# A change to a kernel

A Trainium2 kernel in Tile. Each change is traced through the code before it is run; then its result is given, and at the end why.

## The inputs

From the reference program:

~~~python
D_MODEL = 1024
BATCH = 1
SEQ = 1024
DEPTH = 1
HEAD_DIM = 64
ATTN_HEADS = 8
ATTN_WIDTH = ATTN_HEADS * HEAD_DIM
ROPE_DIM = HEAD_DIM // 4
ROPE_THETA = 500000.0
DILATED_PATTERNS = ((128, 1), (512, 4), (2048, 16))
HG_HEADS = 4
HG_EXPAND = 128
HG_VDIM = 128
HG_KDIM = HG_HEADS * HG_EXPAND
HG_WIDTH = HG_HEADS * HG_VDIM
HG_CHUNK = 64
MIX_WIDTH = ATTN_WIDTH + HG_WIDTH
IN_SIZES = (ATTN_WIDTH, ATTN_WIDTH, ATTN_WIDTH, HG_KDIM, HG_KDIM, HG_WIDTH, HG_WIDTH)
IN_COLS = sum(IN_SIZES)
D_FF = 2816
EPS = 1e-6
NEG_INF = -1e30
kernel_name = 'hymba_longnet_hgrn2_macaron_block'
_drawn_inputs = setup_inputs
def setup_inputs(seed: int = 0) -> dict:
    key = jax.random.key(seed)
    ks = jax.random.split(key, 20)
    f32 = jnp.float32
    def nrm(k, shape, fan_in):
        return jax.random.normal(k, shape, f32) * (fan_in ** -0.5)
    def gain(k, shape):
        return 1.0 + 0.02 * jax.random.normal(k, shape, f32)
    return {
        'x': jax.random.normal(ks[0], (BATCH, SEQ, D_MODEL), f32),
        'ffn1_norm': gain(ks[1], (DEPTH, D_MODEL)),
        'ffn1_w1': nrm(ks[2], (DEPTH, D_MODEL, D_FF), D_MODEL),
        'ffn1_w3': nrm(ks[3], (DEPTH, D_MODEL, D_FF), D_MODEL),
        'ffn1_w2': nrm(ks[4], (DEPTH, D_FF, D_MODEL), D_FF),
        'mix_norm': gain(ks[5], (DEPTH, D_MODEL)),
        'w_in': nrm(ks[6], (DEPTH, D_MODEL, IN_COLS), D_MODEL),
        'q_norm': gain(ks[7], (DEPTH, HEAD_DIM)),
        'k_norm': gain(ks[8], (DEPTH, HEAD_DIM)),
        'hg_lb_logits': 0.1 * jax.random.normal(ks[9], (DEPTH + 1, HG_KDIM), f32),
        'hg_out_norm': gain(ks[10], (DEPTH, HG_VDIM)),
        'w_out': nrm(ks[11], (DEPTH, MIX_WIDTH, D_MODEL), MIX_WIDTH),
        'ffn2_norm': gain(ks[12], (DEPTH, D_MODEL)),
        'ffn2_w1': nrm(ks[13], (DEPTH, D_MODEL, D_FF), D_MODEL),
        'ffn2_w3': nrm(ks[14], (DEPTH, D_MODEL, D_FF), D_MODEL),
        'ffn2_w2': nrm(ks[15], (DEPTH, D_FF, D_MODEL), D_FF),
    }
def setup_inputs(seed=0):
    import zlib
    import numpy as np
    out = dict(_drawn_inputs(seed))
    spreads = {}
    factors = {'ffn1_norm': 5.018,
     'mix_norm': 3.17,
     'q_norm': 8.0,
     'k_norm': 8.0,
     'hg_out_norm': 6.46,
     'ffn2_norm': 7.812}
    for name, (base, spread) in spreads.items():
        noise = np.random.default_rng([zlib.crc32(name.encode()), seed]).standard_normal(out[name].shape)
        drawn = base * np.exp(spread * noise) if base else spread * noise
        out[name] = __import__('jax').numpy.asarray(drawn.astype(out[name].dtype))
    for name, factor in factors.items():
        out[name] = (out[name] * factor).astype(out[name].dtype)
    return out
~~~

## The kernel

This version passes the check below. Parts that the changes do not touch are left out, as marked.

~~~python
from contextlib import ExitStack
import numpy as np
import concourse.bass as bass
import concourse.tile as tile
from concourse import mybir
from concourse.masks import make_identity
from concourse._compat import with_exitstack
F32 = mybir.dt.float32
F32R = mybir.dt.float32r
I32 = mybir.dt.int32
BF16 = mybir.dt.bfloat16
AF = mybir.ActivationFunctionType
ALU = mybir.AluOpType
AX = mybir.AxisListType
PSUM = bass.MemoryType.PSUM
DRAM = bass.MemoryType.DRAM
P = 128
S = 1024
D = 1024
FF = 2816
NT = S // P
KT = D // P
FT = FF // P
HD = 64
NPAIR = 4
HG = 4
SEQ = "aosacaasacabcaca"
# ... lines 28 to 34 stand in the diff
NCH = S // CH
EPS = 1e-6
BIG = 1e30
PATTERNS = ((128, 1), (512, 4), (2048, 16))
@with_exitstack
def hymba_kernel(ctx: ExitStack, tc: tile.TileContext, a, out, stop=None):
    nc = tc.nc
    mm = nc.tensor.matmul
    cst = ctx.enter_context(tc.tile_pool(name="cst", bufs=1))
    ident = cst.tile([P, P], F32, name="ident")
    make_identity(nc, ident)
    nhalf = cst.tile([P, 8], F32, name="nhalf")
    nc.vector.memset(nhalf, -0.5)
    eps_t = cst.tile([P, 1], F32, name="eps_t")
# ... lines 49 to 55 stand in the diff
        nc.scalar.copy(rhi, src)
# ... lines 57 to 72 stand in the diff
        for g in range(2):
            pt = ps.tile([P, 4, P], F32, tag=tag, name=f"pt{t}_{g}", bufs=bufs)
            for k in range(4):
                nc.tensor.transpose(pt[:, k, :], xn[:, (4 * g + k) * P:(4 * g + k + 1) * P], ident)
            res.append(pt)
        return res
    def load_gain(name, wk):
# ... lines 80 to 89 stand in the diff
            return wk.tile([P, 512], F32, tag="tmp", name=f"{n}_{t}", bufs=4)
        p1, p2 = [flat(p) for p in transposed(t, xn, ps, tag, bufs)]
        if t < 4:
            split(unit(0, 0), unit(0, 1), p1)
            split(unit(1, 0), unit(1, 1), p2)
            return
        t1, t2, t3, t4 = (tmp(f"t{i}") for i in range(4))
        nc.vector.tensor_sub(t1, p1, val(0, 0))
        nc.gpsimd.tensor_sub(t1, t1, val(0, 1))
        x12 = t3
        nc.scalar.copy(x12, p1)
        nc.vector.tensor_sub(t3, p2, x12)
        split(unit(2, 0), unit(2, 1), p2)
        nc.vector.tensor_sub(t2, p2, t1)
        split(unit(5, 0), unit(5, 1), t3, nc.gpsimd)
        split(unit(3, 0), unit(3, 1), t1, TEng(nc))
        split(unit(4, 0), unit(4, 1), t2)
        nc.gpsimd.tensor_sub(t4, val(1, 0), t2)
        nc.gpsimd.tensor_add(t4, t4, val(1, 1))
        split(unit(6, 0), unit(6, 1), t4)
    def hidden(i, cb, wa, wb, wc, ps, nraw=4):
        w13 = a[f"ffn{i + 1}_w13"]
        raws, first, gates = {}, {}, {}
        def load(fp, wi, c):
            r = wa.tile([P, KT, P], F32, tag="raw", name=f"raw{fp}_{wi}_{c}", bufs=nraw)
            nc.sync.dma_start(r, w13[2 * fp + c, wi])
            raws[fp, wi, c] = flat(r[:, 0:4, :]), flat(r[:, 4:8, :])
        def parts(src):
            w = wa.tile([P, 2, 512], F32R, tag="w", name="wparts", bufs=4)
            split(w[:, 0, :], w[:, 1, :], src)
            return w
        def product(bank, w, c, start):
# ... lines 122 to 128 stand in the diff
        def out(fp, wi, r, c, ap, res):
            if wi == 0:
                nc.scalar.activation(res, ap, AF.Silu)
                gates[fp, r, c] = res
# ... lines 133 to 139 stand in the diff
            bank = ps.tile([P, 4, P], F32, tag="y", name=f"ba{fp}_{wi}", bufs=6)
            product(bank, parts(a11), 0, True)
            c1 = half(f"c1{fp}_{wi}")
            nc.scalar.copy(c1, flat(bank))
            first[fp, wi] = bank, c1
            return a12, bank
        def early2(fp, wi, a12, bank):
            product(bank, parts(a12), 1, False)
            out(fp, wi, 0, 0, flat(bank), half(f"u{fp}", "u", 2) if wi == 0 else None)
        prepared = {}
        def prepare(fp, wi):
            load(fp, wi, 1)
            (a11, a12), (a21, a22) = raws[fp, wi, 0], raws.pop((fp, wi, 1))
            s1, s2, s3, s4 = (wc.tile([P, 512], F32, tag="s", name=f"s{j}", bufs=4) for j in range(4))
            nc.gpsimd.tensor_add(s1, a21, a22)
            nc.gpsimd.tensor_sub(s2, s1, a11)
            nc.gpsimd.tensor_sub(s3, a11, a21)
            nc.gpsimd.tensor_sub(s4, a12, s2)
            prepared[fp, wi] = a22, s1, s2, s3, s4
        def late(fp, wi, a12=None):
            if (fp, wi) not in prepared:
                prepare(fp, wi)
            bank, c1 = first.pop((fp, wi))
            a22, s1, s2, s3, s4 = prepared.pop((fp, wi))
            bb = ps.tile([P, 4, P], F32, tag="y", name=f"bb{fp}_{wi}", bufs=6)
            bc = ps.tile([P, 4, P], F32, tag="y", name=f"bc{fp}_{wi}", bufs=6)
            u2, u3 = half(f"u2{fp}_{wi}"), half(f"u3{fp}_{wi}")
            product(bb, parts(s2), 4, True)
            nc.vector.tensor_add(u2, flat(bb), c1)
            if a12 is not None:
                early2(fp, wi, *a12)
            product(bb, parts(s3), 5, False)
            nc.vector.tensor_add(u3, flat(bb), c1)
            product(bc, parts(s1), 3, True)
            nc.vector.tensor_add(u3, flat(bc), u3)
            out(fp, wi, 1, 1, u3, u3)
            product(bb, parts(a22), 6, False)
            nc.vector.tensor_add(c1, flat(bb), c1)
            out(fp, wi, 1, 0, c1, c1)
            product(bc, parts(s4), 2, False)
            nc.vector.tensor_add(u2, flat(bc), u2)
            out(fp, wi, 0, 1, u2, u2)
        begun = {}
        def ahead(steps):
            for what, fp, wi in steps:
                if what == 1:
                    begun[fp, wi] = early(fp, wi)
                elif what == 2:
                    early2(fp, wi, *begun[fp, wi])
                else:
                    prepare(fp, wi)
        def rest():
            for fp in range(FT // 2):
                for wi in range(2):
                    if (fp, wi) in begun:
                        late(fp, wi)
# ... lines 196 to 238 stand in the diff
        with tc.manual_schedule(engines=ORDERED1):
            xn = {}
            for t in range(NT + 1):
# ... lines 242 to 281 stand in the diff
    mixA = mp.tile([P, NPAIR, S], F32, name="mixA")
    mc = mx.enter_context(ExitStack())
    mp = mc.enter_context(tc.tile_pool(name="mixc", bufs=1, side="right", reuse_waits="tile"))
    gn = mp.tile([P, 4, HD], F32, name="gn")
    nc.scalar.dma_start(gn[:, 0:2, :], a["q_norm"])
    nc.scalar.dma_start(gn[:, 2:4, :], a["k_norm"])
# ... lines 288 to 301 stand in the diff
    lm = mp.tile([P, HG], F32, name="lm")
    nc.vector.tensor_tensor(lm, lg[:, 0, :], lg[:, 1, :], op=ALU.max)
    for i in range(2):
        nc.vector.tensor_sub(lg[:, i, :], lg[:, i, :], lm)
    nc.scalar.activation(lg, lg, AF.Exp)
    nc.vector.tensor_add(lm, lg[:, 0, :], lg[:, 1, :])
    nc.vector.reciprocal(lm, lm)
    nc.vector.tensor_mul(lb[:, 0, :], lg[:, 0, :], lm)
    nc.vector.tensor_scalar(lb[:, 1, :], lb[:, 0, :], -1.0, 1.0, op0=ALU.mult, op1=ALU.add)
    ww = mc.enter_context(tc.tile_pool(name="ww", bufs=1, side="right", reuse_waits="tile"))
    with ExitStack() as st:
        hp = st.enter_context(tc.tile_pool(name="hg", bufs=2, side="right", reuse_waits="tile"))
        ps = st.enter_context(tc.tile_pool(name="psh", bufs=2, space=PSUM, reuse_waits="tile"))
# ... lines 315 to 317 left out
        fst = hp.tile([P, S], F32, name="fst", bufs=1)
        nc.gpsimd.memset(fst, 0.0)
        zero = hp.tile([P, P], F32, name="zero", bufs=1)
        nc.gpsimd.memset(zero, 0.0)
        def project(j):
            u = [ps.tile([P, 512], F32, tag="pj", name=f"pj{j}_{h}", bufs=3) for h in range(2)]
            w = []
            for c in range(2):
# ... lines 326 to 336 stand in the diff
            return hp.tile([P, S], F32, tag=n, name=n, bufs=bufs)
        nat = 0
        for h in range(HG):
            uf, uq, ui, ug = (slice(0, 0),) * 4
            uf = project(4 * h)
            f = wide("f", 1)
            for c in range(2):
                nc.scalar.activation(f[:, c * 512:c * 512 + 512], uf[c], AF.Sigmoid)
            nc.vector.tensor_scalar(f, f, lb[:, 1, h:h + 1], lb[:, 0, h:h + 1], op0=ALU.mult, op1=ALU.add)
            kd = wide("kd")
            nc.vector.tensor_scalar(kd, f, -1.0, 1.0, op0=ALU.mult, op1=ALU.add)
# ... lines 348 to 351 left out
            nc.vector.tensor_tensor_scan(FP, f, fst, 0.0, op0=ALU.mult, op1=ALU.add)
# ... lines 353 to 358 left out
            nc.vector.tensor_tensor(ke.rearrange("p (n c) -> p n c", c=CH), kd.rearrange("p (n c) -> p n c", c=CH),
                                    fl.unsqueeze(2).broadcast_to([P, NCH, CH]), op=ALU.mult)
            uq = project(4 * h + 1)
            qd = wide("qd")
            for c in range(2):
                cs = slice(c * 512, c * 512 + 512)
                nc.vector.tensor_mul(qd[:, cs], uq[c], FP[:, cs])
            ui = project(4 * h + 2)
            vt = wide("vt", 1)
            for c in range(2):
                nc.scalar.copy(vt[:, c * 512:c * 512 + 512], ui[c])
            v = hp.tile([P, NT, P], F32, tag="v", name=f"v{h}")
            kt = hp.tile([P, NT, P], F32, tag="kt", name=f"kt{h}")
            for src, dst in ((vt, v), (ke, kt)):
                for g in range(2):
                    pt = ps.tile([P, 4, P], F32, tag="m", name=f"hpt{h}_{g}", bufs=3)
                    for k in range(4):
                        c = 4 * g + k
                        nc.tensor.transpose(pt[:, k, :], src[:, c * P:(c + 1) * P], ident)
                    nc.scalar.copy(dst[:, 4 * g:4 * g + 4, :], pt)
            ug = project(4 * h + 3)
            for c in range(2):
                nc.scalar.activation(mixR[:, h, c * 512:c * 512 + 512], ug[c], AF.Silu)
            state = zero
            for half in range(2):
                R = ps.tile([P, 4, P], F32, tag="R", name=f"R{h}_{half}")
                for q in range(4):
                    t = 4 * half + q
                    tsl = slice(t * P, (t + 1) * P)
                    am = attm[nat % 3]
                    nat += 1
                    pa = ps.tile([P, P], F32, tag="m", name=f"pa{h}_{t}", bufs=3)
                    mm(pa, kd[:, tsl], qd[:, tsl], start=True, stop=True)
                    nc.vector.copy_predicated(am, tril, pa)
                    mm(R[:, q, :], v[:, t, :], am, start=True, stop=False, skip_group_check=True)
                    for c in range(2):
                        n = 2 * t + c
                        csl = slice(n * CH, n * CH + CH)
                        rows = slice(c * CH, c * CH + CH)
                        mm(R[:, q, c * CH:c * CH + CH], state, qd[:, csl], start=False, stop=(c == 1),
                           skip_group_check=True)
                        if n < NCH - 1:
                            pu = ps.tile([P, P], F32, tag="m", name=f"pu{h}_{n}", bufs=3)
                            mm(pu, kt[rows, t, :], v[rows, t, :], start=True, stop=True)
                            ns = hp.tile([P, P], F32, tag="st", name=f"st{h}_{n}", bufs=3)
                            nc.vector.scalar_tensor_tensor(ns, state, fl[:, n:n + 1], pu, op0=ALU.mult, op1=ALU.add)
                            state = ns
                sq = hp.tile([P, 512], F32, tag="sq", name=f"sq{h}_{half}", bufs=1)
                nc.scalar.activation(sq, R, AF.Square)
                pss = ps.tile([P, 512], F32, tag="m", name=f"pss{h}_{half}", bufs=3)
                mm(pss, ones, sq, start=True, stop=True)
                rs = hp.tile([P, 512], F32, tag="rs", name=f"rs{h}_{half}", bufs=1)
                nc.scalar.activation(rs, pss, AF.Sqrt, scale=1.0 / P, bias=eps_t)
                nc.vector.reciprocal(rs, rs)
                nc.vector.tensor_mul(rs, R.rearrange("p a b -> p (a b)"), rs)
                m = mixR[:, h, half * 512:half * 512 + 512]
                nc.vector.scalar_tensor_tensor(m, rs, won, m, op0=ALU.mult, op1=ALU.mult)
    with ExitStack() as st:
        ap = st.enter_context(tc.tile_pool(name="at", bufs=2, side="right", reuse_waits="tile"))
        ps = st.enter_context(tc.tile_pool(name="psa", bufs=2, space=PSUM, reuse_waits="tile"))
        wt, kv, qs, prob = {}, {}, {}, {}
        def weights(pr):
            for k in range(0, KT, 2):
                raw = ww.tile([P, 2, 384], F32, tag="raw", name=f"araw{pr}_{k}", bufs=3)
                nc.sync.dma_start(raw, a["w_at"][pr, :, k:k + 2, :])
                w = ww.tile([P, 2, 2, 384], F32R, tag="w", name=f"aw{pr}_{k}", bufs=4)
# ... lines 425 to 437 stand in the diff
            if t % 4 == 0:
                kk = ap.tile([P, 2, 2, 512], F32R, tag="kk", name=f"kk{pr}_{t}", bufs=3)
                V = ap.tile([P, 4, 2, HD + 1], F32, tag="V", name=f"V{pr}_{t}", bufs=3)
                nc.gpsimd.memset(V[:, :, :, HD:HD + 1], 1.0)
                kv[pr, t // 4] = kk, V
            V = kv[pr, t // 4][1]
            sq = ap.tile([P, 256], F32, tag="sq", name=f"asq{pr}_{t}")
            nc.scalar.activation(sq, pj[:, 0:256], AF.Square)
            qk = ap.tile([P, 4, HD], F32, tag="qk", name=f"qk{pr}_{t}")
            nc.vector.tensor_tensor(qk, pj[:, 0:256].rearrange("p (g d) -> p g d", g=4), gn, op=ALU.mult)
            nc.scalar.copy(V[:, t % 4, :, 0:HD], pj[:, 256:384].rearrange("p (h d) -> p h d", h=2))
            ss = ap.tile([P, 4], F32, tag="ss", name=f"ass{pr}_{t}")
            nc.vector.tensor_reduce(out=ss, in_=sq.rearrange("p (g d) -> p g d", g=4), op=ALU.add, axis=AX.X)
            nc.vector.tensor_scalar(ss, ss, 1.0 / HD, EPS, op0=ALU.mult, op1=ALU.add)
# ... lines 452 to 460 left out
            nc.gpsimd.tensor_tensor(out=rst, in0=ss, in1=nhalf[:, 0:4], op=ALU.pow)
            qk2 = ap.tile([P, 4, 2, HD], F32, tag="qk2", name=f"qk2{pr}_{t}")
            nc.vector.tensor_tensor(qk2, qk.unsqueeze(2).broadcast_to([P, 4, 2, HD]),
                                    rst.unsqueeze(2).unsqueeze(3).broadcast_to([P, 4, 2, HD]), op=ALU.mult)
            qs[pr, t] = qk2
        def stage_b(pr, t):
            kk = kv[pr, t // 4][0]
            csl = slice((t % 4) * P, (t % 4 + 1) * P)
            qk2 = qs.pop((pr, t))
            pt = ps.tile([P, 4, P], F32, tag="tr", name=f"apt{pr}_{t}")
            for g in range(4):
                nc.tensor.transpose(pt[:, g, :], qk2[:, g, :, :].rearrange("p a d -> p (a d)"), ident)
            qHL = ap.tile([P, 2, P], F32R, tag="qHL", name=f"qHL{pr}_{t}", bufs=3)
            nc.scalar.copy(qHL, pt[:, 0:2, :])
            nc.vector.tensor_sub(qHL[HD:P], pt[HD:P, 0:2, :], qHL[HD:P].bitcast(F32))
            split(kk[:, 0, :, csl], kk[:, 1, :, csl], pt[:, 2:4, :])
            qs[pr, t] = qHL
            yield
        def stage_s(pr, t):
            qHL = qs.pop((pr, t))
            nk = (t + 1) * P
            for h in range(2):
                pr_ = ap.tile([P, S], F32, tag="p", name=f"p{pr}_{t}_{h}", bufs=4)
# ... lines 484 to 495 left out
                nc.scalar.activation(pr_[:, :nk], pr_[:, :nk], AF.Exp, bias=nm[:, 0:1], scale=-1.0)
                prob[pr, t, h] = pr_
                yield
        def stage_c(pr, t):
            pTs = []
            for h in range(2):
                pr_ = prob.pop((pr, t, h))
                pT = ap.tile([P, NT, P], F32, tag="pT", name=f"pT{pr}_{t}_{h}")
                for j0 in range(0, t + 1, 4):
                    j1 = min(t + 1, j0 + 4)
                    pp = ps.tile([P, 4, P], F32, tag="tr", name=f"pp{pr}_{t}_{h}_{j0}")
# ... lines 507 to 510 left out
                    else:
                        nc.scalar.copy(pT[:, j0:j1, :], pp[:, :j1 - j0, :])
                pTs.append(pT)
                yield
            po = ps.tile([P, 2, HD + 1], F32, tag="o", name=f"po{pr}_{t}", bufs=1)
            for h in range(2):
                for j in range(t + 1):
                    mm(po[:, h, :], pTs[h][:, j, :], kv[pr, j // 4][1][:, j % 4, h, :], start=(j == 0), stop=(j == t))
                if h == 0:
                    yield
# ... lines 521 to 523 left out
            nc.vector.tensor_tensor(ao, po[:, :, 0:HD], rc.unsqueeze(2).broadcast_to([P, 2, HD]), op=ALU.mult)
            yield
            pt = ps.tile([P, 4, P], F32, tag="tr", name=f"aot{pr}_{t}")
            nc.tensor.transpose(pt[:, 0, :], ao.rearrange("p h d -> p (h d)"), ident)
            nc.scalar.copy(mixA[:, pr, t * P:(t + 1) * P], pt[:, 0, :])
        def go(g, n=1):
            for _ in range(n):
                if g is not None:
                    next(g, None)
        steps = [(pr, t) for pr in range(NPAIR) for t in range(NT)]
        weights(0)
        gc = None
        with tc.manual_schedule(engines=ORDERED):
            for i in range(len(steps) + 4):
                old = gc
                ga = stage_a(*steps[i]) if i < len(steps) else None
                gs = stage_s(*steps[i - 2]) if 2 <= i < len(steps) + 2 else None
# ... lines 541 to 567 stand in the diff
        wa = pool("f2a", st=s4, side="right")
        s5 = ctx.enter_context(ExitStack())
        ps = pool("pso", st=s5, space=PSUM)
        ahead, rest = hidden(1, cb, wa, wb, wc, ps)
        wk = pool("n2", st=st, side="right")
        order = [4, 5, 6, 7, 0, 1, 2, 3]
        g3 = load_gain("ffn2_norm", wk)
        for n, g in enumerate(groups):
# ... lines 576 to 582 stand in the diff
                    split(wo[hf][:, 0, :], wo[hf][:, 1, :], raw[:, hf * 512:hf * 512 + 512])
                for t in g:
                    for l, j in ((0, 0), (0, 1), (1, 0)):
                        for hf in range(2):
# ... lines 587 to 618 stand in the diff
        r = [w[0].reshape(KT, P, FT, P).transpose(2, 1, 0, 3) for w in (w1, w3)]
        return c(np.stack(r, axis=1))
    def row(v):
        return c(np.broadcast_to(v.reshape(1, -1), (P, v.size)))
    win = i["w_in"][0].reshape(KT, P, 7, 4, P)
    heads = np.stack([win[:, :, s] for s in (4, 3, 5, 6)], axis=3)
    pairs = np.stack([win[:, :, s] for s in (0, 1, 2)], axis=3)
    d = {
        "x": c(i["x"].reshape(NT, P, D)),
        "ffn1_w13": w13(i["ffn1_w1"], i["ffn1_w3"]),
        "ffn2_w13": w13(i["ffn2_w1"], i["ffn2_w3"]),
        "ffn1_w2": c(i["ffn1_w2"].reshape(FT, P, D)),
        "ffn2_w2": c(i["ffn2_w2"].reshape(FT, P, D)),
        "w_hg": c(heads.transpose(2, 3, 1, 0, 4).reshape(16, P, KT, P)),
        "w_at": c(pairs.transpose(2, 1, 0, 3, 4).reshape(NPAIR, P, KT, 384)),
        "w_out": c(i["w_out"].reshape(KT, P, D)),
        "ffn1_norm": row(i["ffn1_norm"]),
        "mix_norm": row(i["mix_norm"]),
# ... lines 637 to 643 left out
    ang = (np.arange(S, dtype=np.float32)[:, None] * inv[None, :]).astype(np.float64)
    co, si = np.cos(ang), np.sin(ang)
    tab = np.stack([np.concatenate([co, co], 1), np.concatenate([-si, si], 1)], 1).astype(np.float32)
    d["rope"] = c(tab.reshape(NT, P, 2, 16).transpose(1, 0, 2, 3))
    dist = (S - P) + np.arange(P)[:, None] - np.arange(S)[None, :]
    times = sum(((dist >= 0) & (dist <= w) & (dist % dl == 0)).astype(np.int64) for w, dl in PATTERNS)
    d["maskn"] = np.where(times > 0, -np.log(np.maximum(times, 1)), BIG).astype(np.float32)
# ... lines 651 to 653 left out
def kernel(**inputs):
# ... lines 655 to 662 left out
    out = nc.dram_tensor("out_x", (NT, P, D), F32, kind="ExternalOutput").ap()
# ... lines 664 to 667 left out
~~~

## The check

Each version is built for the chip and then run in the instruction-level simulator with its race detector on. The run must end, and the outputs must be finite and agree with the reference within bounds. A version can fail by a data race, a semaphore race, a deadlock, NaN or inf, wrong values, a read of memory that it has not written, or a refusal by the build. The simulator fills memory that was never written with NaN and refuses most reads of bytes that still belong to an earlier tile. Tile gives a tile its slot at its first write; tiles of one tag take their slots in the order in which the code first writes them, while other ready work may be reordered; a deadlock over slots is found when the kernel is built. The race detector takes semaphore waits and drains, with what follows from them, as order. Queue order serves between TensorE's matmuls and transposes, except in the row-tile case below; on another engine it does not order a compute instruction's write after an earlier compute instruction's read, whatever the distance. It also counts as data races, when nothing orders them, two engines on one PSUM bank and 32-partition quadrant, reads included; two matmuls from different row tiles of one tiling mode into one bank and quadrant; and two Pool instructions in which different Q7 cores both read or both write the same 16 partitions, the cores being counted from each operand's start partition. A wait on an engine's compute instruction covers its earlier compute instructions. Most reads of SBUF or PSUM bytes last written under another tensor's name are refused, padding included.

## Change 1, to the kernel above

~~~diff
--- before.py
+++ after.py
@@ -28,7 +28,20 @@
 AHEAD1 = {5: [(1, 0, 0)], 6: [(1, 0, 1), (2, 0, 0)], 7: [(1, 1, 0), (2, 0, 1), (3, 0, 0), (1, 1, 1), (2, 1, 0), (2, 1, 1)]}
 AHEAD2 = {6: [(1, 0, 0)], 7: [(1, 0, 1), (2, 0, 0), (3, 0, 0), (2, 0, 1)]}
 TEng = lambda nc: nc.vector
-XNP = ()
+TAKE = (((0, 1), (1, 1), (2, 1)), ((0, 0), (1, 0), (2, 0), (3, 1)), ((3, 0), (4, 1), (5, 1), (4, 0), (6, 1)),
+        ((7, 1), (5, 0), (6, 0), (7, 0)))
+CHUNKS = (2, 3, 3, 3)
+PLACE = [(c, k) for c, n in enumerate(CHUNKS) for k in range(n)]
+NRAW = (4, 4)
+BPOOL = ()
+WORK = (2, 2, 1)
+EQ = 1
+TLAST = 4
+HPOOL = (0, 1)
+XADD = {(1, 1): 0, (1, 2): 1, (2, 1): 2, (2, 2): 3}
+HOFF = (200,200,200,200,1,1,1,1)
+TRP = (('y', 6),)
+ORDEREDY = {mybir.EngineType.PE, mybir.EngineType.DVE, mybir.EngineType.Activation, mybir.EngineType.Pool}
 ORDERED1 = {mybir.EngineType.PE}
 ORDERED = {mybir.EngineType.PE}
 CH = 64
@@ -49,7 +62,8 @@
     nc.vector.memset(eps_t, EPS)
     dram = ctx.enter_context(tc.tile_pool(name="dram", bufs=1, space=DRAM))
     xs = [[dram.tile([P, D], F32, name=f"xs{i}_{t}") for t in range(NT)] for i in range(2)]
-    gd = [[[dram.tile([P, 512], F32, name=f"gd{i}_{f}_{j}") for j in range(2)] for f in range(FT)] for i in range(2)]
+    gd = [[[dram.tile([P, 2, 2 * n, 256], F32, name=f"gd{i}_{c}_{j}") for j in range(2)] for c, n in enumerate(CHUNKS)]
+          for i in range(2)]
     def pool(name, bufs=1, st=ctx, **kw):
         return st.enter_context(tc.tile_pool(name=name, bufs=bufs, reuse_waits="tile", **kw))
     def split(rhi, rlo, src, eng=None):
@@ -57,16 +71,18 @@
         (eng or nc.vector).tensor_sub(rlo, src, rhi.bitcast(F32))
     def flat(x):
         return x.rearrange("p a b -> p (a b)")
-    def normed(t, x_t, gain_bc, wk, bufs=2, eng=None):
-        junk = wk.tile([P, D], BF16, tag="junk", name=f"junk{t}")
+    def rms(t, x_t, junk, wk, eps=EPS):
         ss = wk.tile([P, 1], F32, tag="ss", name=f"ss{t}", bufs=2)
         nc.scalar.activation(junk, x_t, AF.Square, accum_out=ss)
         ms = wk.tile([P, 1], F32, tag="ms", name=f"ms{t}", bufs=2)
-        nc.vector.tensor_scalar(ms, ss, 1.0 / D, EPS, op0=ALU.mult, op1=ALU.add)
+        nc.vector.tensor_scalar(ms, ss, 1.0 / D, eps, op0=ALU.mult, op1=ALU.add)
         rstd = wk.tile([P, 1], F32, tag="rstd", name=f"rstd{t}", bufs=2)
         nc.gpsimd.tensor_tensor(out=rstd, in0=ms, in1=nhalf[:, 0:1], op=ALU.pow)
+        return rstd
+    def normed(t, x_t, gain_bc, wk, bufs=2, eps=EPS):
+        rstd = rms(t, x_t, wk.tile([P, D], BF16, tag="junk", name=f"junk{t}"), wk, eps)
         xn = wk.tile([P, D], F32, tag="x", name=f"xn{t}", bufs=bufs)
-        (eng or nc.vector).scalar_tensor_tensor(xn, x_t, rstd, gain_bc, op0=ALU.mult, op1=ALU.mult)
+        nc.vector.scalar_tensor_tensor(xn, x_t, rstd, gain_bc, op0=ALU.mult, op1=ALU.mult)
         return xn
     def transposed(t, xn, ps, tag, bufs):
         res = []
@@ -80,10 +96,12 @@
         g = wk.tile([P, D], F32, tag="gain", name=f"gain_{name}")
         nc.scalar.dma_start(g, a[name])
         return g
+    def operands(pl, order):
+        return {c: pl.tile([P, 4, 2, 512], F32R, name=f"cb{c}") for c in order}
     def token_side(t, xn, cb, wk, ps, tag, bufs):
         s = t % 4
         def unit(c, j):
-            return cb[:, s, 2 * c + j, :]
+            return cb[c][:, s, j, :]
         def val(c, j):
             return unit(c, j).bitcast(F32)
         def tmp(n):
@@ -122,7 +140,7 @@
             for k in range(4):
                 ks = slice(k * P, k * P + P)
                 for wj, bj in ((0, 0), (0, 1), (1, 0)):
-                    mm(bank, w[:, wj, ks], cb[:, :, 2 * c + bj, ks], start=(start and k == 0 and (wj, bj) == (0, 0)),
+                    mm(bank, w[:, wj, ks], cb[c][:, :, bj, ks], start=(start and k == 0 and (wj, bj) == (0, 0)),
                        stop=(k == 3 and wj == 1), skip_group_check=True)
         def half(n, tag="c", bufs=8):
             return wb.tile([P, 512], F32, tag=tag, name=n, bufs=bufs)
@@ -133,7 +151,8 @@
                 return
             g = gates.pop((fp, r, c))
             (nc.vector if (r, c) in ((0, 0), (1, 1)) else nc.gpsimd).tensor_mul(g, g, ap)
-            nc.scalar.dma_start(gd[i][2 * fp + r][c], g)
+            ch, k = PLACE[fp]
+            nc.scalar.dma_start(gd[i][ch][c][:, :, 2 * k + r, :], g.rearrange("p (a b) -> p a b", a=2))
         def early(fp, wi):
             load(fp, wi, 0)
             a11, a12 = raws[fp, wi, 0]
@@ -196,43 +215,183 @@
                     else:
                         late(fp, wi, early(fp, wi))
         return ahead, rest
-    def back(i, ya, yb, ps, finish):
-        later = []
-        for hh in range(2):
-            py = [[ps.tile([P, 512], F32, tag="y", name=f"py{hh}_{q}_{hf}", bufs=8) for hf in range(2)] for q in range(4)]
-            for f in range(FT):
-                yp, n = (ya, 1) if (hh, f) == (0, 0) else (yb, 3)
-                raw = yp.tile([P, 512], F32, tag="graw", name=f"graw{f}", bufs=n)
-                nc.sync.dma_start(raw, gd[i][f][hh])
-                raw2 = yp.tile([P, D], F32, tag="raw", name=f"raw2{f}", bufs=n)
-                nc.sync.dma_start(raw2, a[f"ffn{i + 1}_w2"][f])
-                g = yp.tile([P, 2, 512], F32R, tag="g", name=f"g{f}", bufs=n)
-                split(g[:, 0, :], g[:, 1, :], raw)
-                w = yp.tile([P, 2, D], F32R, tag="w2", name=f"w2{f}", bufs=n)
-                split(w[:, 0, :], w[:, 1, :], raw2)
-                for q in range(4):
-                    for n, (gj, wj) in enumerate(((0, 0), (0, 1), (1, 0))):
+    ORDER = (0, 4, 1, 5, 3, 6, 2)
+    def staging(i, sg):
+        def load(ch):
+            n, f0 = CHUNKS[ch], 2 * sum(CHUNKS[:ch])
+            b = {}
+            for d, e in ((0, 0), (1, 0), (1, 1), (0, 1)):
+                b[e, d] = sg.tile([P, 3, 512], F32, tag=f"b{e}{d}", name=f"b{e}{d}_{ch}")[:, 0:n, :]
+                nc.sync.dma_start(b[e, d], a[f"ffn{i + 1}_w2"][f0 + e:f0 + 2 * n:2, :, d * 512:d * 512 + 512]
+                                  .rearrange("k p d -> p k d"))
+            return b
+        return load
+    def back(i, b, load, sg, wa, wb, wc, so, ac, ps, plus, last, finish):
+        acc = {t: ac.tile([P, D], F32, name=f"acc{i}_{t}") for t in reversed(range(NT))}
+        nch = len(CHUNKS)
+        todo, early = [], []
+        def work(n):
+            for _ in range(n):
+                if todo:
+                    todo.pop(0)[1]()
+        def prep(ch, b):
+            n = CHUNKS[ch]
+            (b11, b12), (b21, b22) = (b[0, 0], b[0, 1]), (b[1, 0], b[1, 1])
+            o = {}
+            t2 = sg.tile([P, 3, 512], F32, tag="t2", name=f"t2_{ch}")[:, 0:n, :]
+            def first(k):
+                def go():
+                    nc.gpsimd.tensor_sub(b12[:, k, :], b22[:, k, :], b12[:, k, :])
+                    nc.gpsimd.tensor_add(t2[:, k, :], b12[:, k, :], b11[:, k, :])
+                return go
+            early.extend(first(k) for k in range(n))
+            src = {0: b11, 4: t2, 1: b21, 5: b12, 3: b11, 6: b21, 2: b22}
+            def step(c):
+                o[c] = so.tile([P, 3, 2, 512], F32R, tag=f"o{c}", name=f"o{c}_{ch}")
+                def piece(k):
+                    def go():
+                        split(o[c][:, k, 0, :], o[c][:, k, 1, :], src[c][:, k, :],
+                              nc.gpsimd if (c, k) in BPOOL else None)
+                        if c == 0:
+                            nc.gpsimd.tensor_sub(b11[:, k, :], b22[:, k, :], t2[:, k, :])
+                        elif c == 1:
+                            nc.gpsimd.tensor_sub(b21[:, k, :], b21[:, k, :], t2[:, k, :])
+                    return go
+                todo.extend(((ch, c), piece(k)) for k in range(n))
+            return o, step
+        def sums(ch, q):
+            n = CHUNKS[ch]
+            a1, a2 = [], []
+            for e, l in ((0, a1), (1, a2)):
+                r = wa.tile([P, 3, 256], F32, tag="raw", name=f"ar{ch}_{q}_{e}", bufs=NRAW[i])
+                nc.sync.dma_start(r[:, 0:n, :], gd[i][ch][q // 2][:, q % 2, e::2, :])
+                l += [r[:, 0:n, 0:P], r[:, 0:n, P:2 * P]]
+            (a11, a21), (a12, a22) = a1, a2
+            yield
+            s1, s2 = (wc.tile([P, 3, P], F32, tag="s", name=f"ys{j}", bufs=4)[:, 0:n, :] for j in (1, 2))
+            nc.gpsimd.tensor_add(s1, a21, a22)
+            nc.gpsimd.tensor_sub(s2, s1, a11)
+            yield {0: a11, 4: s2, 1: a12}
+            nc.gpsimd.tensor_sub(a21, a11, a21)
+            yield {5: a21, 3: s1, 6: a22}
+            s4 = wc.tile([P, 3, P], F32, tag="s", name="ys4", bufs=4)[:, 0:n, :]
+            nc.gpsimd.tensor_sub(s4, a12, s2)
+            yield {2: s4}
+        seq = [(ch, q) for ch in range(nch) for q in range(4)]
+        gens, srcs, parts, banks, ops, steps = {}, {}, {}, {}, {}, {}
+        def start(p):
+            if p < len(seq):
+                gens[p] = sums(*seq[p])
+                next(gens[p])
+                srcs[p] = {}
+        def more(p):
+            if p < len(seq):
+                srcs[p].update(next(gens[p]))
+        def parted(p, j):
+            if j >= 7:
+                p, j = p + 1, j - 7
+            if p < len(seq):
+                n = CHUNKS[seq[p][0]]
+                w = wa.tile([P, 2, 512], F32R, tag="w", name="wparts", bufs=4)
+                v = [w[:, l, 0:n * P].rearrange("p (k t) -> p k t", k=n) for l in range(2)]
+                split(v[0], v[1], srcs[p][ORDER[j]])
+                parts[p, j] = v
+        def pair(p):
+            ch, q = seq[p]
+            n = CHUNKS[ch]
+            c1 = wb.tile([P, 512], F32, tag="c", name=f"yc{ch}_{q}", bufs=8)
+            y = {(r, d): acc[2 * q + r][:, d * 512:d * 512 + 512] for r in range(2) for d in range(2)}
+            bank = {}
+            def product(j, x, new):
+                if new:
+                    bank[x] = ps.tile([P, 512], F32, tag="y", name=f"y{x}{ch}_{q}", bufs=6)
+                v, c = parts.pop((p, j)), ORDER[j]
+                while any(w[0] == (ch, c) for w in todo):
+                    work(1)
+                for k in range(n):
+                    for wj, bj in ((0, 0), (0, 1), (1, 0)):
+                        mm(bank[x], v[wj][:, k, :], ops[ch][c][:, k, bj, :],
+                           start=(new and k == 0 and (wj, bj) == (0, 0)),
+                           stop=(k == n - 1 and wj == 1), skip_group_check=True)
+                if q == 3 and ch + 1 < nch:
+                    steps[ch + 1](c)
+            base = c1 if ch == 0 else None
+            def add(r, d, x, base=None):
+                nc.vector.tensor_add(y[r, d], bank[x], y[r, d] if base is None else base)
+            for j, (x, new) in enumerate((("a", True), ("b", True), ("a", False), ("b", False), ("c", True), ("b", False), ("c", False))):
+                parted(p, j + 2)
+                product(j, x, new)
+                if j == 0:
+                    nc.scalar.copy(c1, bank["a"])
+                    if ch > 0:
+                        for r, d in ((0, 1), (1, 1), (1, 0)):
+                            nc.gpsimd.tensor_add(y[r, d], y[r, d], c1)
+                elif j == 1:
+                    add(0, 1, "b", base)
+                elif j == 2:
+                    if ch == 0:
+                        nc.scalar.copy(y[0, 0], bank["a"])
+                    else:
+                        add(0, 0, "a")
+                elif j == 3:
+                    add(1, 1, "b", base)
+                elif j == 4:
+                    add(1, 1, "c")
+                elif j == 5:
+                    add(1, 0, "b", base)
+                else:
+                    add(0, 1, "c")
+                if j == 0:
+                    start(p + 2)
+                elif j in (3, 4, 5):
+                    more(p + 1)
+                if early and (q > 1 or j % 2):
+                    early.pop(0)()
+                work(WORK[0 if q == 3 else 1 if q == 0 or ch + 1 < nch else 2])
+        with tc.manual_schedule(engines=ORDEREDY):
+            ops[0], steps[0] = prep(0, b)
+            while early:
+                early.pop(0)()
+            start(0)
+            start(1)
+            for c in ORDER[0:3]:
+                steps[0](c)
+            work(1)
+            more(0)
+            parted(0, 0)
+            work(3)
+            more(0)
+            parted(0, 1)
+            more(0)
+            for c in ORDER[3:7]:
+                steps[0](c)
+            for p, (ch, q) in enumerate(seq):
+                if q == 0:
+                    if ch + 1 < nch:
+                        b = load(ch + 1)
+                    else:
+                        last()
+                if q == EQ and ch + 1 < nch:
+                    ops[ch + 1], steps[ch + 1] = prep(ch + 1, b)
+                if (ch, q) in XADD:
+                    for t in (2 * XADD[ch, q], 2 * XADD[ch, q] + 1):
                         for hf in range(2):
-                            mm(py[q][hf], g[:, gj, q * P:q * P + P], w[:, wj, hf * 512:hf * 512 + 512],
-                               start=(f == 0 and n == 0), stop=(f == FT - 1 and n == 2))
-            for r in later:
-                r()
-            for q in range(4):
-                r = finish(4 * hh + q, py[q])
-                if r is not None:
-                    if hh == 0:
-                        later.append(r)
-                    else:
-                        r()
+                            cs = slice(hf * 512, hf * 512 + 512)
+                            todo.append((None, plus(t, hf, acc[t][:, cs], cs)))
+                pair(p)
+                if ch == nch - 1:
+                    two = [finish(t, acc[t]) for t in (2 * q + 1, 2 * q)]
+                    todo.extend((None, g) for gs in zip(*two) for g in gs)
+        return lambda: work(len(todo))
     big = ctx.enter_context(ExitStack())
     st = ctx.enter_context(ExitStack())
     cbp = pool("cb1", st=big)
-    cb = cbp.tile([P, 4, 14, 512], F32R, name="cb1")
-    wa = pool("f1a", st=st)
-    wb = pool("f1b", st=st)
-    wc = pool("f1c", st=st)
+    cb = operands(cbp, ORDER)
+    wa = pool("f1a", st=st, side="right")
+    wc = pool("f1c", st=st, side="right")
+    wb = pool("f1b", st=st, side="right")
     ps = pool("ps1", st=st, space=PSUM)
-    ahead, rest = hidden(0, cb, wa, wb, wc, ps, 5)
+    ahead, rest = hidden(0, cb, wa, wb, wc, ps, NRAW[0])
     with ExitStack() as s2:
         wk = pool("n1", st=s2, side="right")
         g1 = load_gain("ffn1_norm", wk)
@@ -242,40 +401,59 @@
                 if t < NT:
                     x_t = wk.tile([P, D], F32, tag="xi", name=f"x{t}", bufs=2)
                     nc.sync.dma_start(x_t, a["x"][t])
-                    xn[t] = normed(t, x_t, g1, wk, eng=nc.gpsimd if t in XNP else None)
+                    xn[t] = normed(t, x_t, g1, wk)
                 if t == 0:
                     continue
                 t -= 1
                 token_side(t, xn[t], cb, wk, ps, *(("tr", 2), ("y", 6))[t % 2])
                 if t in AHEAD1:
                     ahead(AHEAD1[t])
-    s2 = ctx.enter_context(ExitStack())
-    ya = pool("y1a", st=s2, side="right")
+    sg = pool("y1s", st=st, side="right")
+    load = staging(0, sg)
+    b = load(0)
     rest()
-    st.close()
+    big.close()
+    so = pool("y1o", st=big)
+    for c in ORDER:
+        so.tile([P, 3, 2, 512], F32R, tag=f"o{c}", name=f"o{c}_")
+    ac = pool("y1c", st=st, side="right")
+    wk = pool("n1b", st=st, side="right")
+    g2 = []
+    def gain():
+        for hf in range(2):
+            g2.append(wb.tile([P, 512], F32, tag="u", name=f"g2_{hf}", bufs=2))
+            nc.scalar.dma_start(g2[hf], a["mix_norm"][:, hf * 512:hf * 512 + 512])
+    def plus1(t, hf, acc, cs):
+        x_t = wb.tile([P, 512], F32, tag="c", name=f"xo{t}_{hf}", bufs=8)
+        nc.sync.dma_start(x_t, a["x"][t][:, cs])
+        return lambda: nc.vector.scalar_tensor_tensor(acc, x_t, 2.0, acc, op0=ALU.mult, op1=ALU.add)
+    def done1(t, acc):
+        nc.sync.dma_start(xs[0][t], acc)
+        normal[t] = acc
+        rstd = []
+        def one():
+            rstd.append(rms(t, acc, wb.tile([P, D], BF16, tag="c", name=f"junk{t}", bufs=8), wk, 4 * EPS))
+        def two():
+            for hf in range(2):
+                cs = slice(hf * 512, hf * 512 + 512)
+                nc.vector.scalar_tensor_tensor(acc[:, cs], acc[:, cs], rstd[0], g2[hf], op0=ALU.mult, op1=ALU.mult)
+        return one, two
+    normal = {}
+    rest = back(0, b, load, sg, wa, wb, wc, so, ac, ps, plus1, gain, done1)
     big.close()
     hp_ = pool("hplain", st=big)
-    hH = hp_.tile([P, KT, S], F32R, name="hH")
-    hL = hp_.tile([P, KT, S], F32R, name="hL")
-    with s2:
-        yp = pool("y1", st=s2)
-        wk = pool("n1b", st=s2)
-        ps = pool("ps1b", st=s2, space=PSUM)
-        g2 = load_gain("mix_norm", wk)
-        def done1(t, py):
-            x_t = wk.tile([P, D], F32, tag="xo", name=f"xo{t}", bufs=4)
-            nc.scalar.dma_start(x_t, a["x"][t])
-            for hf in range(2):
-                c = x_t[:, hf * 512:hf * 512 + 512]
-                nc.vector.scalar_tensor_tensor(c, py[hf], 0.5, c, op0=ALU.mult, op1=ALU.add)
-            nc.scalar.dma_start(xs[0][t], x_t)
-            xn = normed(t, x_t, g2, wk, 5)
-            def rest():
-                for g, pt in enumerate(transposed(t, xn, ps, "y", 8)):
-                    ks, tsl = slice(4 * g, 4 * g + 4), slice(t * P, (t + 1) * P)
-                    split(hH[:, ks, tsl], hL[:, ks, tsl], pt)
-            return rest
-        back(0, ya, yp, ps, done1)
+    hH, hL = [], []
+    for hf in range(2):
+        hH.append(hp_.tile([P, KT, 512], F32R, name=f"hH{hf}"))
+        hL.append(hp_.tile([P, KT, 512], F32R, name=f"hL{hf}"))
+    for t in range(NT):
+        if t == TLAST:
+            rest()
+        with tc.high_priority(HOFF[t]):
+            for g, pt in enumerate(transposed(t, normal[t], ps, *TRP[t % len(TRP)])):
+                ks, tsl = slice(4 * g, 4 * g + 4), slice(t % 4 * P, (t % 4 + 1) * P)
+                split(hH[t // 4][:, ks, tsl], hL[t // 4][:, ks, tsl], pt)
+    st.close()
     mx = ctx.enter_context(ExitStack())
     mp = mx.enter_context(tc.tile_pool(name="mix", bufs=1, side="right", reuse_waits="tile"))
     mixR = mp.tile([P, HG, S], F32, name="mixR")
@@ -288,14 +466,14 @@
     nc.vector.tensor_scalar(gn[:, 0:2, :], gn[:, 0:2, :], -(HD ** -0.5), None, op0=ALU.mult)
     rope = mp.tile([P, NT, 2, 16], F32, name="rope")
     nc.scalar.dma_start(rope, a["rope"])
-    maskn = mp.tile([P, S], F32, name="maskn")
-    nc.scalar.dma_start(maskn, a["maskn"])
     tril = mp.tile([P, P], I32, name="tril")
     nc.scalar.dma_start(tril, a["tril"])
     ones = mp.tile([P, P], F32, name="ones")
     nc.vector.memset(ones, 1.0)
     won = mp.tile([P, 1], F32, name="won")
     nc.scalar.dma_start(won, a["hg_out_norm"])
+    maskn = mp.tile([P, S], F32, name="maskn")
+    nc.scalar.dma_start(maskn, a["maskn"])
     lg = mp.tile([P, 2, HG], F32, name="lg")
     nc.scalar.dma_start(lg, a["hg_lb"])
     lb = mp.tile([P, 2, HG], F32, name="lb")
@@ -326,11 +504,11 @@
                 raw = ww.tile([P, 4, P], F32, tag="raw", name=f"hraw{j}_{c}", bufs=3)
                 nc.sync.dma_start(raw, a["w_hg"][j, :, 4 * c:4 * c + 4, :])
                 w.append(ww.tile([P, 2, 4, P], F32R, tag="w", name=f"hw{j}_{c}", bufs=4))
-                split(w[c][:, 0], w[c][:, 1], raw)
+                split(w[c][:, 0], w[c][:, 1], raw, nc.gpsimd if j in HPOOL else None)
             for h in range(2):
                 for k in range(KT):
                     for wj, r in ((0, hH), (0, hL), (1, hH)):
-                        mm(u[h], w[k // 4][:, wj, k % 4, :], r[:, k, h * 512:h * 512 + 512],
+                        mm(u[h], w[k // 4][:, wj, k % 4, :], r[h][:, k, :],
                            start=(k == 0 and (wj, r) == (0, hH)), stop=(k == KT - 1 and wj == 1))
             return u
         def wide(n, bufs=2):
@@ -425,13 +603,13 @@
                 split(w[:, 0], w[:, 1], raw)
                 wt[pr, k], wt[pr, k + 1] = w[:, :, 0, :], w[:, :, 1, :]
         def stage_a(pr, t):
-            tsl = slice(t * P, (t + 1) * P)
+            tsl = slice(t % 4 * P, (t % 4 + 1) * P)
             pj = ps.tile([P, 384], F32, tag="pj", name=f"apj{pr}_{t}", bufs=2)
             n = 0
             for k in range(KT):
                 w = wt[pr, k]
                 for l, j in ((hH, 0), (hH, 1), (hL, 0)):
-                    mm(pj, l[:, k, tsl], w[:, j, :], start=(n == 0), stop=(n == 3 * KT - 1))
+                    mm(pj, l[t // 4][:, k, tsl], w[:, j, :], start=(n == 0), stop=(n == 3 * KT - 1))
                     n += 1
                 if k < KT - 1:
                     yield
@@ -541,27 +719,23 @@
                 gc = stage_c(*steps[i - 3]) if 3 <= i < len(steps) + 3 else None
                 gb = stage_b(*steps[i - 1]) if 1 <= i < len(steps) + 1 else None
                 d = dict(a=ga, o=old, s=gs, c=gc, b=gb)
+                if i == len(steps):
+                    big.close()
+                    cb = operands(pool("cb2", st=big), (2, 3, 4, 5))
                 for g in SEQ:
                     go(d[g])
+                for t, u in TAKE[i - len(steps)] if i >= len(steps) else ():
+                    v = [cb[2 * (1 + t // 4) + u][:, t % 4, j, :].rearrange("p (m c) -> p m c", m=4) for j in range(2)]
+                    split(v[0], v[1], (mixA, mixR)[u][:, :, t * P:(t + 1) * P])
                 if i < len(steps) and steps[i][1] == NT - 1 and steps[i][0] + 1 < NPAIR:
                     weights(steps[i][0] + 1)
     mc.close()
-    big.close()
-    cbp = pool("cb2", st=big)
-    cb = cbp.tile([P, 4, 14, 512], F32R, name="cb2")
+    cb.update(operands(pool("cb2b", st=big), (0, 1, 6)))
     s4 = ctx.enter_context(ExitStack())
     with ExitStack() as st:
         groups = ((0, 1, 2), (3, 4, 5), (6, 7))
         def mixed(t, m, j):
-            return cb[:, t % 4, 4 * (1 + t // 4) + 2 * (m // 4) + j, (m % 4) * P:(m % 4) * P + P]
-        now = tc.cur_priority
-        for n, g in enumerate(groups):
-            tc.cur_priority = now + 400 * n
-            for src, u in ((mixR, 2), (mixA, 0)):
-                for t in g:
-                    v = [cb[:, t % 4, 4 * (1 + t // 4) + u + j, :].rearrange("p (m c) -> p m c", m=4) for j in range(2)]
-                    split(v[0], v[1], src[:, :, t * P:(t + 1) * P])
-        tc.cur_priority = now
+            return cb[2 * (1 + t // 4) + m // 4][:, t % 4, j, (m % 4) * P:(m % 4) * P + P]
         mx.close()
         wb = pool("f2b", st=s4, side="right")
         wc = pool("f2c", st=s4, side="right")
@@ -576,7 +750,7 @@
             py = {(t, hf): ps.tile([P, 512], F32, tag="y", name=f"po{t}_{hf}", bufs=6) for t in g for hf in range(2)}
             for m in order:
                 raw = wa.tile([P, D], F32, tag="raw", name=f"oraw{m}", bufs=4)
-                nc.sync.dma_start(raw, a["w_out"][m])
+                last = nc.sync.dma_start(raw, a["w_out"][m])
                 wo = []
                 for hf in range(2):
                     wo.append(wa.tile([P, 2, 512], F32R, tag="w", name=f"wo{m}_{hf}", bufs=4))
@@ -587,32 +761,42 @@
                             mm(py[t, hf], mixed(t, m, l), wo[hf][:, j, :],
                                start=(m == order[0] and (l, j) == (0, 0)), stop=(m == order[-1] and l == 1))
             xo = {}
-            for t in g:
-                xo[t] = wk.tile([P, D], F32, tag="xo", name=f"xo2{t}", bufs=3)
-                nc.sync.dma_start(xo[t], xs[0][t])
+            with tc.issue_after(last.ins):
+                for t in g:
+                    xo[t] = wk.tile([P, D], F32, tag="xo", name=f"xo2{t}", bufs=3)
+                    nc.sync.dma_start(xo[t], xs[0][t])
             for t in g:
                 for hf in range(2):
                     c = xo[t][:, hf * 512:hf * 512 + 512]
-                    nc.vector.tensor_add(c, py[t, hf], c)
+                    nc.vector.scalar_tensor_tensor(c, py[t, hf], 2.0, c, op0=ALU.mult, op1=ALU.add)
                 nc.scalar.dma_start(xs[1][t], xo[t])
-                token_side(t, normed(t, xo[t], g3, wk), cb, wk, ps, "tr", 2)
+                token_side(t, normed(t, xo[t], g3, wk, eps=4 * EPS), cb, wk, ps, "tr", 2)
                 if t in AHEAD2:
                     ahead(AHEAD2[t])
     with ExitStack() as s2:
-        ya = pool("y2a", st=s2, side="right")
+        sg = pool("y2s", st=s2, side="right")
+        load = staging(1, sg)
+        b = load(0)
         rest()
-        s5.close()
         big.close()
-        yp = pool("y2", st=s2)
-        ps = pool("ps2b", st=s2, space=PSUM)
-        def done2(t, py):
-            x_t = yp.tile([P, D], F32, tag="xo", name=f"xo{t}", bufs=4)
-            nc.scalar.dma_start(x_t, xs[1][t])
-            for hf in range(2):
-                c = x_t[:, hf * 512:hf * 512 + 512]
-                nc.vector.scalar_tensor_tensor(c, py[hf], 0.5, c, op0=ALU.mult, op1=ALU.add)
-                nc.sync.dma_start(out[t, :, hf * 512:hf * 512 + 512], c)
-        back(1, ya, yp, ps, done2)
+        so = pool("y2o", st=s2)
+        for c in ORDER:
+            so.tile([P, 3, 2, 512], F32R, tag=f"o{c}", name=f"o{c}_")
+        ac = pool("y2c", st=s2, side="right")
+        def plus2(t, hf, acc, cs):
+            x_t = wb.tile([P, 512], F32, tag="c", name=f"xo{t}_{hf}", bufs=8)
+            nc.sync.dma_start(x_t, xs[1][t][:, cs])
+            return lambda: nc.vector.tensor_add(acc, acc, x_t)
+        def done2(t, acc):
+            x_t = sg.tile([P, D], F32, tag=("b00", "b01", "b10", "b11")[t % 4], name=f"xo{t}")
+            def half(hf):
+                def go():
+                    cs = slice(hf * 512, hf * 512 + 512)
+                    nc.scalar.activation(x_t[:, cs], acc[:, cs], AF.Copy, scale=0.5)
+                    nc.sync.dma_start(out[t, :, cs], x_t[:, cs])
+                return go
+            return half(1 - t % 2), half(t % 2)
+        back(1, b, load, sg, wa, wb, wc, so, ac, ps, plus2, lambda: None, done2)()
 def _lay_out(i):
     c = np.ascontiguousarray
     def w13(w1, w3):
~~~

### Trace

1. Hunks, in order.
- Constants: TAKE, CHUNKS=(2,3,3,3), PLACE, NRAW, WORK, XADD, TRP and others. `gd` becomes DRAM tiles [P,2,2n,256] per chunk and token half.
- `rms` is split out of `normed`, with an `eps` argument. `cb` becomes a dict of seven [P,4,2,512] F32R tiles.
- `out` stores gates through PLACE.
- `back` is rewritten: `staging` (tags b00..b11), t2, o0..o6, `acc`, tags raw, w, s, c, and PSUM tag y with 6 bufs.
- Phase 1 setup, `plus1`, `done1`, and hH/hL as two halves each. The maskn load moves.
- Projections index `r[h]` and `l[t//4]`; `project` may split on Pool.
- The attention tail closes `big`, opens cb2 and performs TAKE; cb2b follows after the loop.
- Output projection: factor 2.0, `issue_after`, 4*EPS. Phase 2 gets `plus2` and `done2`.

2. Are the gate indices right? sum(CHUNKS)=11=FT//2, so PLACE covers fp 0..10. `out` writes `[:, :, 2 * k + r, :]` for r 0,1 and both c, which fills every row. `sums` reads `[:, q % 2, e::2, :]`, n rows of 256 tokens, from half q//2. Columns 0:P are token tile 2q and P:2P are tile 2q+1, matching `acc[2 * q + r]`. The weight slice `f0+e:f0+2*n:2` has n entries; for ch=3, f0=16 and rows 16..21. Every byte read was written under that name.

3. Is the algebra right? `first` gives b12=B22-B12=T3 and t2=T3+B11=T2. Piece c=0 splits B11, then sets b11=B22-t2=B12-B11=T1. Piece c=1 splits B21, then sets b21=B21-T2=-T4. The A side has s1=A21+A22, s2=s1-A11, a21=A11-A21, s4=A12-s2. Bank a holds M1, copied to c1, then M1+M2=C11. Bank b holds M6, then M6+M7, then that minus M4. Bank c holds M5, then M5+M3. So (0,1) gets c1+M6+M5+M3, (1,1) gets c1+M6+M7+M5, and (1,0) gets c1+M6+M7-M4. These are Winograd's sums. For ch>0, Pool adds c1 to those three and (0,0) takes bank a whole. Each holds.

4. Are sources present when `parted` asks? The generator has one bare yield (taken by `start`) and three dict yields; `more` runs three times, at j=3,4,5 of the previous pair. `parted(p+1,0)` runs at j=5, after the first `more`; `parted(p+1,1)` at j=6 wants op 4, also in the first dict. Pair 0 gets its three `more` calls before the loop. For the last pair, p+1=16 is stopped by `p < len(seq)`.

5. Can the pieces overtake chunk data? `load(ch+1)` at q=0 writes tags with one buffer while some pieces of chunk ch are still in `todo`. The new tile takes the slot after the old one's release, which depends on all its accessors. `while any(w[0] == (ch, c) for w in todo)` forces every piece out by the end of q=0. `prep` comes at q=1, and its three Pool steps are emitted at j=1,3,5, behind those pieces in Pool order. The o tiles of ch+1 are first written after q=3's product c, the last reader of the old ones. No cycle of waits forms.

6. Do the shared tags suffice? raw: pairs p and p+1 hold four slots; `start(p + 2)` at j=0 issues sync DMAs that wait for p's last use, `parted(p,5)` at j=3, and their data is needed only at j=3 of pair p+1. Sync is not in ORDEREDY. s: at j=3 the live tile is p's s4 (read at j=4), leaving three slots for s1 and s2; the new s4 at j=5 fits. w: three live of four. c: four xo and one or two c1 or junk tiles in eight, the xo tiles consumed within 14 `work` calls. y: three banks per pair of six, plus tr's two, makes eight.

7. Is the residual right and complete? XADD names quadrants 0..3, each after chunk 0 initialised acc. acc=y+2x is twice the true residual. `rms` with 4*EPS halves rstd exactly, so the normalised value is unchanged. The projection does 2*py+2x1, again with 4*EPS; `plus2` adds 2x2, and `done2` scales by 0.5. The factor of two is consistent at every consumer.

8. Is `normal` scaled before transposing? Four finish items per quadrant follow each last-chunk pair. q=0, 1 and 2 drain in the next pair (7, 7 and 14 calls). Tiles 6 and 7 remain, and `if t == TLAST: rest()` emits them before t=6. `xs[0][t]` is stored before the in-place scaling, and Tile tracks the write after that read. rstd has two buffers, and one(t1), one(t0), two(t1), two(t0) uses two.

9. Does the space fit? Phase 1 hidden: cb 114688, f1a 32768, f1b 20480, f1c 8192, n1 30720+192, constants 576, total 207616. Back: y1o 7*12288=86016, right pools 61440+30720+32768+192=125120, constants 576, total 211712 bytes. The limit is about 208 KiB, about 212,800 bytes, leaving about 1,100. The old phase with five raw buffers also sums to 211712. Phase 2's back lacks the 192: 211520. All fit.

10. Is the early cb2 safe? At i=32 `stage_a` is exhausted: SEQ has eight a's for seven yields and an end. hH/hL have no later reader, and 65536 bytes replace 65536. mixA for step i-3 finishes as `old` one iteration later: t=5 at 33, t=6 at 34, t=7 at 35. TAKE uses (5,0), (6,0), (7,0) at 35 after the SEQ loop, and (4,0) at 34. Both u values cover t 0..7. `cb[2*(1+t//4)+u]` equals `mixed`'s index with m//4=u. `token_side(t)` for t>=4 overwrites the mixed rows of t and t-4, both consumed by that group's matmuls or an earlier group's.

11. Operand legality. Pool gets only SBUF operands, among them raw, b tiles, c1 and acc. PSUM reads are by DVE and ACT. `(wj, r) == (0, hH)` now compares lists; the same list is equal by identity of elements, and hL's tiles differ, as in the old tile comparison. `done2` reuses b tags: 4096 of 6144 bytes, after chunk 3's pieces were emitted.

12. Do the dummy `so.tile(... name=f"o{c}_")` tiles hold a slot? A tile takes its slot at its first write and these have none, so o{c}_0 is not blocked. `issue_after(last.ins)` puts xo loads behind the last w_out load; that load waits on earlier matmuls only, so no loop.

13. Weighing. No certain fault was found. The riskiest new access is the reload of the b tags while pieces of the old chunk remain queued, closed by the `while any(...)` loop and the release over all accessors. What remains is builder behaviour with fully ordered engines and a tight space sum. The forecast is a pass.

Verdict before the run: it passes the check (chance of passing: 79 in 100).

### Result

The version passed the check.

## Why change 1 passed

A near version read memory that it had not written, or went out of bounds:

~~~text
RuntimeError: Attempt to read data for sbuf tensor o2_3_4934 (id: 680) accessed memory that's potentially conflicting with
  - o2_2_4404 (line 250, id: 608)
~~~

From that version to this one:

~~~diff
--- before.py
+++ after.py
@@ -234,5 +234,5 @@
             for _ in range(n):
                 if todo:
-                    todo.pop(0)()
+                    todo.pop(0)[1]()
         def prep(ch, b):
             n = CHUNKS[ch]
@@ -258,5 +258,5 @@
                             nc.gpsimd.tensor_sub(b21[:, k, :], b21[:, k, :], t2[:, k, :])
                     return go
-                todo.extend(piece(k) for k in range(n))
+                todo.extend(((ch, c), piece(k)) for k in range(n))
             return o, step
         def sums(ch, q):
@@ -307,4 +307,6 @@
                     bank[x] = ps.tile([P, 512], F32, tag="y", name=f"y{x}{ch}_{q}", bufs=6)
                 v, c = parts.pop((p, j)), ORDER[j]
+                while any(w[0] == (ch, c) for w in todo):
+                    work(1)
                 for k in range(n):
                     for wj, bj in ((0, 0), (0, 1), (1, 0)):
@@ -346,5 +348,5 @@
                 if early and (q > 1 or j % 2):
                     early.pop(0)()
-                work(WORK[0 if q == 3 else 1 if ch + 1 < nch else 2])
+                work(WORK[0 if q == 3 else 1 if q == 0 or ch + 1 < nch else 2])
         with tc.manual_schedule(engines=ORDEREDY):
             ops[0], steps[0] = prep(0, b)
@@ -376,9 +378,9 @@
                         for hf in range(2):
                             cs = slice(hf * 512, hf * 512 + 512)
-                            todo.append(plus(t, hf, acc[t][:, cs], cs))
+                            todo.append((None, plus(t, hf, acc[t][:, cs], cs)))
                 pair(p)
                 if ch == nch - 1:
                     two = [finish(t, acc[t]) for t in (2 * q + 1, 2 * q)]
-                    todo.extend(g for gs in zip(*two) for g in gs)
+                    todo.extend((None, g) for gs in zip(*two) for g in gs)
         return lambda: work(len(todo))
     big = ctx.enter_context(ExitStack())
~~~

The easiest break is a product that reads an operand piece not yet issued. `steps[ch + 1](c)` queues three pieces per product in the q=3 pair, while `WORK[0]` = 2 runs only two. So 21 are queued and 14 run. Seven are left: the last of op 3, three of op 6, three of op 2.

For ch=3, q=0, the near version's `WORK[0 if q == 3 else 1 if ch + 1 < nch else 2]` gives 1 per product. Six pieces run before product j=6, so `o2_3` piece k=2 is still queued when the matmul for op 2 reads it. The tile already holds the slot through pieces 0 and 1, but those bytes were last written as `o2_2`. The message names exactly that pair. The deciding rule, given by the check and the message, is that most reads of bytes still belonging to an earlier tile are refused, this matmul's operand read among them.

Two changes stop it. `1 if q == 0 or ch + 1 < nch` raises the rate to 2, so all seven are gone after j=3. `while any(w[0] == (ch, c) for w in todo)` issues any leftover piece before its product. By the count the rate alone suffices at this place, and the loop guards whatever rate is chosen. Either line alone is not run.

On a chip. No chip run of this version is shown, and a pass in the simulator leaves that open.

The trace in hindsight. Step 5 found the protecting loop, but asked about reloading the b tags. The shown risk was `ops[ch][c]` being read before its last piece is issued. Step 13 repeats this: "the reload of the b tags" is not what the near version broke on, and no step counted the seven leftover pieces.

Step 5 is false in "behind those pieces in Pool order": with `BPOOL = ()` every split is a ScalarE copy and a VectorE subtraction, and only pieces of c=0 and c=1 add a Pool subtraction, so Pool order does not cover the splits; Tile's dependencies must.

Step 12 is false in "waits on earlier matmuls only": the `raw` slot of a w_out load is read by the splits into `wo`, so the load waits on earlier splits, which in turn wait on matmuls for the `w` slots. Its conclusion that no loop forms still holds.

The space sums 207616 and 211712 and the eight a's recount correctly. The pass settles the doubts of step 13 about ordered engines and space for this build.

To carry over. When operand preparation is spread over a work queue drained at set rates, count the queued and drained pieces at the chunk boundary, the last chunk included, and check that each operand's pieces are issued before its product.
